# A change to a kernel

A Trainium2 kernel in raw Bass. Each change is traced through the code before it is run; then its result is given, and at the end why.

## The inputs

From the reference program:

~~~python
D_MODEL = 1024
BATCH = 1
SEQ = 512
DEPTH = 2
GRID_W = 64
CTX_LEN = 256
N_MIXERS = 2
RMS_EPS = 1e-6
RW_HEAD = 64
RW_WIDTH = D_MODEL
RW_HEADS = RW_WIDTH // RW_HEAD
W_LORA = 64
A_LORA = 64
RW_IN_COLS = 4 * RW_WIDTH + 2 * (W_LORA + A_LORA)
RW_MIX_COLS = 3 * RW_WIDTH + 2 * (W_LORA + A_LORA)
GN_EPS = 64e-5
DA_HEADS = 8
DA_HEAD = 64
DA_VHEAD = 2 * DA_HEAD
DA_QW = DA_HEADS * 2 * DA_HEAD
DA_VW = DA_HEADS * DA_VHEAD
DA_GW = DA_VW
DA_IN_COLS = 2 * DA_QW + DA_VW + DA_GW
SUBLN_EPS = 1e-5
ROPE_THETA = 10000.0
ROPE_FREQS = DA_HEAD // 4
Q_BLOCK = 128
N_A = (DEPTH + 1) // 2
N_B = DEPTH // 2
EPS = 1e-6
N_MOD = 9
GROUP_W = 256
MIX_W = 4 * GROUP_W
FNET_HEADS = 4
FNET_HD = GROUP_W // FNET_HEADS
MLA_HEADS = 4
QK_NOPE = 64
QK_ROPE = 32
AXIS_ROPE = QK_ROPE // 2
V_HD = 64
Q_RANK = 192
KV_RANK = 128
ROPE_BASE = 10000.0
SGU_HEADS = 4
SGU_HD = GROUP_W // SGU_HEADS
SGU_CHUNK = 128
POOL_WINDOWS = (2, 4, 8, 16)
POOL_GROUPS = len(POOL_WINDOWS)
D_FF = 2816
OFF_F = 0
def setup_inputs(seed=0):
    out = dict(first_inputs(seed))
    for name, value in second_inputs(seed + 1).items():
        if name != "x":
            out[name + "_2"] = value
    return out
def setup_inputs(seed=0):
    import zlib
    import numpy as np
    out = dict(_drawn_inputs(seed))
    spreads = {}
    factors = {'norm_g': 6.042,
     'rw_w2': 44.588,
     'rw_a0': 7.036,
     'rw_a2': 7.198,
     'rw_gn_g': 64.0,
     'rw_gn_b': 64.0,
     'da_qn': 42.377,
     'da_kn': 49.826,
     'da_lam': 8.0,
     'da_subln': 177.336,
     'ctx_2': 64.0,
     'c_ctx_2': 20.191,
     'g_ffn1_2': 21.368,
     'g_q_2': 200.0,
     'w_uq_2': 10.314,
     'g_kv_2': 200.0,
     'g_sgu_2': 29.208,
     'b_sgu_2': 200.0,
     's_pool_2': 22.52,
     'g_ffn2_2': 22.216,
     'rw_kk': 6.877,
     'b_ada_2': 8.0,
     'w13_ffn1_2': 4.157,
     'w2_ffn1_2': 4.194,
     'g_mix_2': 6.58,
     'w_in_2': 2.972,
     'w_fnet_2': 23.799,
     'w_ukv_2': 3.398,
     'w_sgu_2': 8.0,
     'w_pool_2': 8.0,
     'w_out_2': 2.939,
     'w13_ffn2_2': 4.161,
     'w2_ffn2_2': 4.17}
    for name, (base, spread) in spreads.items():
        noise = np.random.default_rng([zlib.crc32(name.encode()), seed]).standard_normal(out[name].shape)
        drawn = base * np.exp(spread * noise) if base else spread * noise
        out[name] = jnp.asarray(drawn.astype(out[name].dtype))
    for name, factor in factors.items():
        out[name] = (out[name] * factor).astype(out[name].dtype)
    return out
~~~

## The kernel

This version passes the check below. Parts that the changes do not touch are left out, as marked.

~~~python
import math
from contextlib import ExitStack
import concourse.bass as bass
import numpy as np
from concourse import mybir
from concourse.alu_op_type import AluOpType as ALU
F32 = mybir.dt.float32
F32R = mybir.dt.float32r
ACT = mybir.ActivationFunctionType
AX = mybir.AxisListType.X
P = 128
D = 1024
# ... lines 13 to 15 left out
T = LAT + CTX
# ... lines 17 to 89 left out
    for name, L in (("dft_lat", LAT), ("dft_ctx", CTX)):
# ... lines 91 to 97 left out
        for c0, L in BOTH:
# ... lines 99 to 104 left out
    out, at = {}, 0
# ... lines 106 to 121 left out
SIGNALS = (
    "ada_columns_taken", "ada_row_copied0", "ada_row_done0", "ada_tile_out0", "ada_transposed0", "ada_w_ready0",
    "ada_w_ready1", "am_done", "am_masked", "as_done", "as_ready", "attn_ready", "attn_t_ready", "attn_t_ready_act",
    "attn_t_ready_dve", "attn_transposed", "block_ready", "bonus_ready", "bonus_sum_done", "context_loaded",
# ... lines 126 to 128 left out
    "k_square_ready", "k_sum_done", "k_taken", "kv_copied", "kv_squares_ready", "lam_broadcast", "lam_exps",
# ... lines 130 to 135 left out
    "out_transposed", "pads_zeroed", "pair_done", "pair_params_ready", "pair_w_ready", "piece_done",
    "piece_taken_act", "piece_taken_dve", "pool_order", "pooled", "probs_ready", "proj_done", "pv_done", "pv_taken",
    "q_heads_ready", "q_heads_rotated", "q_projected", "q_squares_ready", "q_taken", "qk_normed", "qk_roped",
    "qk_rotated", "qk_std_ready", "qk_sums_done", "r_ready", "rate_gains_ready", "rates_ready", "residual_loaded",
    "rope_key_copied", "rope_key_ready", "rope_key_rotated", "rt_ready", "scan_done", "scores_done", "silu_ready",
    "silu_zeroed", "squares_added", "squares_ready", "state_ready", "streams_ready", "t_done", "t_ready",
    "tile0_out0", "tile_done0", "tm_ready", "tr_done", "u_copied", "v_blocks_copied", "v_blocks_done", "v_ready",
    "w_ready0", "w_ready1", "x_ready", "xz_done", "y2_done", "y2_ready", "y_done", "y_ready", "z_done", "z_masked",
)
SHARED = {
    "consts_loaded": "ada_columns_taken",
    "even_normed_ready": "ada_w_ready0",
    "first_w_ready0": "attn_ready",
    "first_w_ready1": "attn_transposed",
    "first_w_ready2": "max_ready",
    "first_w_ready3": "probs_ready",
    "g_full_ready0": "ada_row_copied0",
    "g_hi_ready0": "ada_row_done0",
    "g_lo_ready": "ada_tile_out0",
    "group_out0": "ada_transposed0",
    "half_gate_ready": "am_done",
    "lora_in_done": "pv_done",
    "lora_in_ready": "qk_normed",
    "odd_normed_ready": "qk_std_ready",
    "params_loaded": "qk_sums_done",
    "qk_rstd_broadcast": "pair_w_ready",
    "qk_rstd_ready": "norm_gain_ready",
    "silu_a_ready0": "am_masked",
    "stored": "squares_added",
    "tile0_out1": "dve_order",
    "tile1_out0": "norm_std_ready",
    "tile1_out1": "norm_sum_done",
    "tile_done1": "normed_ready",
    "vg_projected": "norm_rstd_broadcast",
    "vg_taken": "norm_rstd_ready",
    "w_hi_ready0": "as_done",
    "w_lo_ready0": "as_ready",
    "wkv_consts_loaded": "scores_done",
    "x_hi_ready": "block_ready",
    "x_lo_ready": "bonus_ready",
    "x_loaded": "ada_w_ready1",
# ... lines 177 to 182 stand in the diff
    "w_sums_made": "t_ready",
    "products_copied": "x_ready",
    "products_added": "u_copied",
}
class Signal:
    def __init__(self, nc, stack, name):
        self.h = stack.enter_context(nc.semaphore(name))
        self.name, self.base, self.per = name, 1, 1
    def at(self, i, k):
        return self.per * i + (self.base + k)
class Chain:
    def __init__(self, eng, own, i=0, before=()):
        self.eng, self.own, self.i, self.count = eng, own, i, dict(before)
    def mark(self, ins, sig=None):
        sig = sig or self.own
        ins.then_inc(sig.h, 1)
        self.count[sig] = self.count.get(sig, 0) + 1
        return sig
    def __call__(self, ins, sig=None):
        sig = self.mark(ins, sig)
        self.eng.wait_ge(sig.h, sig.at(self.i, self.count[sig]))
    def end(self, before={}):
        for sig, n in self.count.items():
            n -= before.get(sig, 0)
            assert n == sig.per, f"{sig.name}: {n} a turn, stated {sig.per}"
class RowNorm:
    def __init__(self, K, C, at, buf):
        self.K, self.C, self.at, self.buf = K, C, at, [b[:, 0:C] for b in buf]
        sig = K.sig
        self.sq_ready, self.acc_ready, self.sum_done = sig("squares_ready"), sig("squares_added"), sig("norm_sum_done")
        self.std_ready, self.rec_ready, self.rstd_done = sig("norm_std_ready"), sig("norm_rstd_ready"), sig("norm_rstd_broadcast")
        self.std, self.rec = K.small[:, 0:C // P], K.small[:, 8:8 + C // P]
    def square(self, act, k):
        if k > 2:
            act.wait_ge(self.acc_ready.h, self.acc_ready.at(0, k - 2))
        self.K.nc.scalar.activation(self.buf[k and 1 + k % 2], self.K.x3(self.K.X)[:, k, 0:self.C], ACT.Square).then_inc(self.sq_ready.h, 1)
    def add(self, dve, L, k):
        dve.wait_ge(self.sq_ready.h, self.sq_ready.at(0, k + 1))
        L(self.K.nc.vector.tensor_tensor(self.buf[0], self.buf[0], self.buf[1 + k % 2], ALU.add), self.acc_ready)
    def root(self, act):
        act.wait_ge(self.sum_done.h, self.sum_done.at(0, 1))
# ... lines 224 to 230 left out
        mm, PS, at = self.K.nc.tensor.matmul, self.K.PS, self.at
# ... lines 232 to 242 left out
class Kernel:
# ... lines 244 to 250 left out
        self.phase_at, _ = offsets(phase_tables())
# ... lines 252 to 281 left out
    def sig(self, name, per=1):
        s = self.signals[name]
        s.per = per
        return s
# ... lines 286 to 292 left out
        at, n = self.const_at[name]
        return self.consts[:, at:at + n]
    def par(self, name):
        at, n = PARAM_AT[name]
# ... lines 297 to 300 left out
        out, at = [], 0
# ... lines 302 to 314 left out
        U, _ = self.carve(self.rwkv_arena()[9], [3 * 772, 772])
# ... lines 316 to 324 left out
        bank = lambda b, n=512: PS[:, b * 512:b * 512 + n]
        row_bank, turn_bank, rstd_bank = bank(6, P), bank(7, P), 4
        mm, tt = nc.tensor.matmul, nc.vector.tensor_tensor
        sig = self.sig
# ... lines 329 to 470 left out
    def linear(self, name, x, segs, gate, C_norm, norm_at, also):
# ... lines 472 to 482 left out
        sig, mm = self.sig, nc.tensor.matmul
# ... lines 484 to 486 left out
        bank = lambda m, c0, n: PS[:, 2 * (m % 4) * 512 + c0:2 * (m % 4) * 512 + c0 + n]
        halves = lambda k: slice(2 * k, 2 * k + 2)
        with nc.Block() as block:
            @block.sync
            def _(sp):
# ... lines 492 to 496 left out
                for n, from_ in enumerate(also["next"]):
# ... lines 498 to 585 left out
    def ffn(self, layer, which, segs, m, gain, tag, following):
# ... lines 587 to 617 left out
        for kind, u in units:
# ... lines 619 to 621 left out
            elif kind == "g":
# ... lines 623 to 631 left out
        splits_at, nxt = [], RING
# ... lines 633 to 658 left out
        tt, stt, mm = nc.vector.tensor_tensor, nc.vector.scalar_tensor_tensor, nc.tensor.matmul
        bank = lambda b, n=H: PS[:, b * 512:b * 512 + n]
        spans = [(0, C)] if C <= 512 else [(0, H), (H, H)]
        sig = self.sig
# ... lines 663 to 683 left out
        with nc.Block() as block:
# ... lines 685 to 698 left out
            def _(pe):
# ... lines 700 to 725 left out
                def quarter(q):
# ... lines 727 to 731 left out
                    elif part == P2:
                        take_bank(b, u_made, 3 * s + 1)
                    elif part == P5:
                        take_bank(b, u_made, 3 * s + 3)
                    elif part == P3:
# ... lines 737 to 764 left out
                for q in order:
# ... lines 766 to 768 left out
                    elif u >= PLAIN:
                        quarter(q)
                    elif part == 0:
# ... lines 772 to 774 left out
            def _(act):
# ... lines 776 to 804 left out
                def after(n):
# ... lines 806 to 812 left out
                    elif strassen and part == P1:
# ... lines 814 to 819 left out
                    elif strassen and part == P6:
# ... lines 821 to 825 left out
                    elif strassen and part == P7:
# ... lines 827 to 829 left out
                    elif strassen and part == P4:
# ... lines 831 to 862 left out
            def _(dve):
# ... lines 864 to 904 left out
                def after(n):
# ... lines 906 to 914 left out
                    elif u < PLAIN and part >= 2:
                        done()
                        gated(u, part - 2, bank(bank_no("g", u, part)))
                    elif u >= PLAIN and part == P2:
# ... lines 919 to 921 left out
                    elif u >= PLAIN and part == P7:
# ... lines 923 to 925 left out
                    elif u >= PLAIN and part == P3:
# ... lines 927 to 1009 left out
    def rwkv(self):
# ... lines 1011 to 1020 left out
        LW = a[1].rearrange("p (j n) -> p j n", n=T)
        Gs, v, bon = (a[2], a[5]), a[3], (a[4], a[10])
        KR = a[6].rearrange("p (w d n) -> p w d n", w=2, n=T)
        Kt, Rt, kb, bb = KR[:, 0], KR[:, 1], two(a[7]), two(a[8])
        rest, W_, W2, spare = a[9], *self.carve(self.ring, [4096, 256, 6912])
        Wp = W_.rearrange("p (k n) -> p k n", n=512)
        U, past_u = self.carve(self.X, [3 * 772, 3828])
        U = U.rearrange("p (j n) -> p j n", n=772)
        tmp, r, k, kkn, aD, E2, sq = self.carve(rest, [772, T, T, T, 2 * T, 2 * NCH * 65, T])
        sw, Ls = self.carve(spare, [2 * T, 2 * T])
        E3, fac = self.carve(past_u, [2 * T, 2 * T])
        aD, sw, Ls, E3, fac = (two(t) for t in (aD, sw, Ls, E3, fac))
        E2 = E2.rearrange("p (d c n) -> p d c n", d=2, n=65)
        bp = sw[:, 0]
        with_own, without = (E2[:, 0, :, 1:65], E2[:, 1, :, 0:64]), (E2[:, 0, :, 0:64], E2[:, 1, :, 1:65])
        MK0, MK1, XR0, XR1, As0, Vt1 = self.carve(rest, 4 * [1536] + [768, 384])
        GK0, GK1, As1, Mst, Nall = self.carve(spare, 2 * [1536] + [768] + 2 * [1536])
        ZT0, ZT1, Vt0 = self.carve(past_u, 2 * [1536] + [384])
        Mst, Nall = (t.rearrange("p (c b d n) -> p c b d n", c=2, b=NB, d=2) for t in (Mst, Nall))
        MK = [t.rearrange("p (b h d w n) -> p b h d w n", b=3, h=2, d=2, w=2) for t in (MK0, MK1)]
        XR = [t.rearrange("p (b d w h n) -> p b d w h n", b=3, d=2, w=2, h=2) for t in (XR0, XR1)]
        As = [t.rearrange("p (h b d n) -> p h b d n", h=2, b=3, d=2) for t in (As0, As1)]
        GK = [t.rearrange("p (b d h x n) -> p b d h x n", b=3, d=2, h=2, x=2) for t in (GK0, GK1)]
        kbb = [t.rearrange("p (b x h n) -> p b x h n", b=3, x=4, h=2) for t in (ZT0, ZT1)]
        Zs = [t[:, 0:768].rearrange("p (c b d n) -> p c b d n", c=2, b=3, d=2) for t in (ZT0, ZT1)]
        Ts = [t[:, 768:1536].rearrange("p (b d c n) -> p b d c n", b=3, d=2, c=2) for t in (ZT0, ZT1)]
        Vt = [t.rearrange("p (b h n) -> p b h n", b=3, h=2) for t in (Vt0, Vt1)]
        EPc = [self.small[:, 400 + 24 * s:424 + 24 * s].rearrange("p (c b d) -> p c b d", c=2, d=2) for s in range(2)]
        kstd, krec, ostd, orec = (self.small[:, 448 + 12 * s:460 + 12 * s] for s in range(4))
        more = self.small[:, 64:64 + 56].rearrange("p (i n) -> p i n", n=7)
        pair = self.par("pair").rearrange("p (i n) -> p i n", n=12)
        bank = lambda b, n=512: PS[:, b * 512:b * 512 + n]
        banks2 = lambda b: PS[:, b * 512:b * 512 + 1024].rearrange("p (h n) -> p h n", n=512)
        half = lambda x: slice(HD * x, HD * x + HD)
        tok = lambda ch: slice(ch * CH, ch * CH + CH)
        bds = [(b, d) for b in range(3) for d in range(2)]
        tiles = [(x, y) for x in range(2) for y in range(2)]
        sig = self.sig
        w_ready, lw_ready, pads, more_ready = sig("pair_w_ready", 16), sig("lora_w_ready", 16), sig("pads_zeroed"), sig("pair_params_ready")
        proj_done, u_copied, gate_ready = sig("proj_done", 4), sig("u_copied", 3), sig("gate_silu_ready")
        lora_done, rates_ready, fac_ready = sig("lora_done", 4), sig("rates_ready", 4), sig("rate_gains_ready", 2)
        ls_ready, exp_ready = sig("log_decay_ready", 2), sig("exps_ready", 4)
# ... lines 1063 to 1069 stand in the diff
        t_done, t_ready = sig("t_done", 10), sig("t_ready", 10)
        tr_done, tm_ready = sig("tr_done", 6), sig("tm_ready", 6)
        hat_done, hat_ready = sig("hat_done", 4), sig("hat_ready", 4)
        g_done, g_ready = sig("g_done", 4), sig("g_ready", 2)
        y_done, y_ready, y2_done, y2_ready = sig("y_done", 4), sig("y_ready", 2), sig("y2_done", 4), sig("y2_ready", 2)
        mn_done, block_ready = sig("mn_done", 8), sig("block_ready", 2)
        o_done, o_copied, rt_ready, mk_summed = sig("o_done", 16), sig("o_copied", 2), sig("rt_ready", 2), sig("mk_summed", 2)
        scan_done, state_ready = sig("scan_done", 44), sig("state_ready", 22)
        oscan_done, o_ready, osum_done = sig("o_scan_done", 2), sig("o_ready"), sig("o_sum_done")
        o_centred, osq_ready, ovar_done, ostd_ready = sig("o_centred"), sig("o_square_ready"), sig("o_var_done"), sig("o_std_ready")
        orec_ready, obc_done, o_scaled = sig("o_rstd_ready"), sig("o_rstd_broadcast", 2), sig("o_scaled")
        pair_done = sig("pair_done")
        shifted_in, tanh_ready = sig("lora_shifted"), sig("lora_tanh_ready")
        ada_ready = [sig(f"ada_w_ready{s}", 16) for s in range(2)]
        rows_done, rows_copied, turned, cols_taken = sig("ada_row_done0", 4), sig("ada_row_copied0"), sig("ada_transposed0"), sig("ada_columns_taken")
        ada_added, back = sig("ada_tile_out0"), sig("residual_loaded", 32)
        ADA = 8
        ada_w = [t.rearrange("p (k n) -> p k n", n=512) for t in (W_, rest[:, 0:4096])]
        sil = self.small[:, 128:128 + 32 * KT].rearrange("p (k n) -> p k n", n=32)
        rows = spare[:, 0:2 * P].rearrange("p (s n) -> p s n", n=P)
        mods = self.mods[:, 32:96].rearrange("p (t c) -> p t c", c=2)
        U_in, tmp_in = self.carve(rest, [3 * 772, 772])
        U_in = U_in.rearrange("p (j n) -> p j n", n=772)
        X3 = self.x3(self.X)
        own = sig("dve_order")
        mm, tt, stt = nc.tensor.matmul, nc.vector.tensor_tensor, nc.vector.scalar_tensor_tensor
        steps = [(s, d) for s in range(1, NCH) for d in range(2)]
        am_bank = lambda e, j: 4 * e + (0, 2, 0)[j]
        K_, R_, V_, G_ = range(4)
        columns_of = {K_: 1, R_: 0, V_: 2, G_: 3}
        proj_bank = {K_: 6, R_: 4, V_: 6, G_: 4}
        lora_bank = lambda i, q: (2, 4, 2 if i else 0, 4 if i else 2)[q]
        with nc.Block() as block:
            @block.sync
            def _(sp):
                for i in range(PAIRS):
                    if i:
                        sp.wait_ge(proj_done.h, proj_done.at(i, 0))
                        sp.dma_start(Wp, self.dram["rw_pair"][i]).then_inc(w_ready.h, 16)
                        sp.wait_ge(lora_done.h, lora_done.at(i, 0))
                    sp.dma_start(W2, self.dram["rw_lora2"][i]).then_inc(lw_ready.h, 16)
# ... lines 1111 to 1113 left out
                for n in range(ADA):
                    if n == 1:
                        sp.wait_ge(o_done.h, o_done.at(PAIRS - 1, 16))
                    elif n:
# ... lines 1118 to 1125 left out
            def _(pool):
# ... lines 1127 to 1130 left out
                for i in range(PAIRS):
                    for e in range(2):
                        pool.wait_ge(am_masked.h, am_masked.at(i, 5 + e))
# ... lines 1134 to 1136 left out
            def _(pe):
# ... lines 1138 to 1173 left out
                def beside_scan(i, nxt, gn):
# ... lines 1175 to 1180 left out
                    else:
                        for m, us in enumerate(outputs(i)):
                            yield us
                            if m % 3 == 2:
                                yield next(keys)
# ... lines 1186 to 1203 left out
                    for _ in range(KT):
                        yield next(receptance)
# ... lines 1206 to 1224 left out
                    pe.wait_ge(bsq_ready.h, bsq_ready.at(nxt, 1))
                    yield from head_sum(6, bp, bsum_done)
# ... lines 1227 to 1262 left out
                def first_products(i, e, j):
                    ba = am_bank(e, j)
                    for q in range(4):
                        d, src, col = q % 2, (kb, bb)[q // 2], 128 * q
                        for h, c in tiles:
# ... lines 1268 to 1270 left out
                            if q == 3:
                                ins.then_inc(am_done.h, 1)
                def inverse_seed(i, e):
                    for n, (b, d) in enumerate(bds):
                        for h, c in tiles:
                            t = tok(2 * (3 * e + b) + c)
                            ins = mm(bank(4 * e + 2 + h)[half(c), n * CH:n * CH + CH], Kt[half(h), d, t], bb[half(h), d, t],
                                     start=True, stop=True)
                            if n == 5:
                                ins.then_inc(as_done.h, 1)
                def level_z(i, e):
                    for n, (b, d) in enumerate(bds):
                        for c, h in tiles:
                            ins = mm(bank(4 * e + c)[half(h), n * CH:n * CH + CH], As[e][half(c), h, b, d], XR[e][half(c), b, d, 0, h],
                                     start=True, stop=True)
                            if n == 5:
                                ins.then_inc(z_done.h, 1)
# ... lines 1288 to 1292 left out
                def level_xz(i, e):
                    for n, (b, d) in enumerate(bds):
                        for h, c in tiles:
                            ins = mm(bank(4 * e + h)[half(c), n * CH:n * CH + CH], Ts[e][half(h), b, d, c], Zs[e][half(h), c, b, d],
                                     start=True, stop=True)
                            if n == 5:
                                ins.then_inc(xz_done.h, 1)
# ... lines 1300 to 1304 left out
                def time_major_hats(i, e, bs, bnk):
                    for m, b in enumerate(bs):
                        sl = slice((3 * e + b) * P, (3 * e + b + 1) * P)
                        for n, src in enumerate((kb[:, 0, sl], kb[:, 1, sl], bb[:, 0, sl], bb[:, 1, sl])):
# ... lines 1309 to 1326 left out
                def transitions(i, e):
                    for n, (b, d) in enumerate(bds):
                        for c, h in tiles:
                            mm(bank(4 * e + c)[half(h), n * CH:n * CH + CH], GK[e][half(c), b, d, h, 1], kbb[e][half(c), b, 2 + d, h],
                               start=True, stop=True)
                        for c, h in tiles:
                            mm(bank(4 * e + 2 + c)[half(h), n * CH:n * CH + CH], kbb[e][half(c), b, d, h], Vt[e][half(c), b, h],
                               start=True, stop=False)
                        for c, h in tiles:
                            ins = mm(bank(4 * e + 2 + c)[half(h), n * CH:n * CH + CH], kbb[e][half(c), b, 2 + d, h],
                                     GK[e][half(c), b, d, h, 0], start=False, stop=True)
                            if n == 5:
                                ins.then_inc(mn_done.h, 1)
                def outputs(i):
                    for e in range(2):
                        pe.wait_ge(mk_summed.h, mk_summed.at(i, e + 1))
                        if e:
                            pe.wait_ge(o_copied.h, o_copied.at(i, 1))
                            pe.wait_ge(rt_ready.h, rt_ready.at(i, 1))
                        for b in range(3):
                            for c, h in tiles:
                                mm(bank(2 + c)[half(h), b * CH:b * CH + CH], Vt[e][half(c), b, h], MK[e][half(c), b, h, 0, 1],
                                   start=True, stop=False)
                            for d in range(2):
                                for c, h in tiles:
                                    ins = mm(bank(2 + c)[half(h), b * CH:b * CH + CH], GK[e][half(c), b, d, h, 0], XR[e][half(c), b, d, 1, h],
                                             start=False, stop=d == 1)
                                    if (b, d) == (2, 1):
                                        ins.then_inc(o_done.h, 1)
                            yield 0.35
                        for n, (b, d) in enumerate(bds):
                            for c, h in tiles:
                                ins = mm(bank(4 + c)[half(h), n * CH:n * CH + CH], GK[e][half(c), b, d, h, 1], XR[e][half(c), b, d, 1, h],
                                         start=True, stop=True)
                                if n == 5:
                                    ins.then_inc(o_done.h, 1)
                            yield 0.12
                def blocks_of(i):
                    pe.wait_ge(streams.h, streams.at(i, 1))
                    pe.wait_ge(gate_ready.h, gate_ready.at(i, 1))
                    for j in range(3):
# ... lines 1368 to 1373 stand in the diff
                        inverse_seed(i, e)
                    for l in range(5):
                        for e in range(2):
                            if l == 0:
                                pe.wait_ge(as_ready.h, as_ready.at(i, e + 1))
                            pe.wait_ge(x_ready.h, x_ready.at(i, 2 * l + e + 1))
                            level_z(i, e)
                            if 1 <= l <= 3:
                                pe.wait_ge(tm_ready.h, tm_ready.at(i, 2 * (l - 1) + e + 1))
                            if l == 4:
                                pe.wait_ge(g_ready.h, g_ready.at(i, e + 1))
                            level_t(i, e)
                        for e in range(2):
                            pe.wait_ge(z_masked.h, z_masked.at(i, 2 * l + e + 1))
                            pe.wait_ge(t_ready.h, t_ready.at(i, 2 * l + e + 1))
                            level_xz(i, e)
                            if l <= 2:
                                time_major(i, e, l)
                            if l == 3:
                                g_products(i, e)
                            if l == 4:
                                time_major_hats(i, e, (0, 1), 4 * e + 2)
                    for e in range(2):
                        pe.wait_ge(x_ready.h, x_ready.at(i, 10 + e + 1))
                        y_products(i, e, (0, 1), y_done)
                    for e in range(2):
                        pe.wait_ge(hat_ready.h, hat_ready.at(i, e + 1))
                        y_products(i, e, (2,), y2_done)
                        time_major_hats(i, e, (2,), 4 * e + 3)
                    for e in range(2):
                        pe.wait_ge(y_ready.h, y_ready.at(i, e + 1))
                        pe.wait_ge(y2_ready.h, y2_ready.at(i, e + 1))
# ... lines 1406 to 1413 stand in the diff
                        to, before = ORDER[d][s], ORDER[d][s - 1]
                        for h in range(2):
                            mm(bank(d)[half(h), 0:CH], Mst[half(h), to % 2, to // 2, d], Nall[half(h), before % 2, before // 2, d],
                               start=True, stop=True).then_inc(scan_done.h, 1)
                        owed += 1.55 if i + 1 < PAIRS else 0.8
                        while owed > 0:
                            owed -= next(fill, 3)
                    pe.wait_ge(state_ready.h, state_ready.at(i, 22))
                    for c in range(NCH):
                        ds_ = [d for d in range(2) if ORDER[d][0] != c]
                        for d in ds_:
                            before = ORDER[d][ORDER[d].index(c) - 1]
                            for h in range(2):
                                ins = mm(PS[half(h), CH * c:CH * c + CH], Nall[half(h), before % 2, before // 2, d], Rt[half(h), d, tok(c)],
                                         start=d == ds_[0], stop=d == ds_[-1])
                                if (c, d) == (NCH - 1, ds_[-1]):
                                    ins.then_inc(oscan_done.h, 1)
                    for _ in fill:
                        pass
                def last_norm(gn):
                    tile = lambda n: (*tile_rows(n), *tile_turn(n))
                    pe.wait_ge(o_ready.h, o_ready.at(gn, 1))
                    for _ in head_sum(2, Y[:, gn], osum_done):
                        pass
                    tile(5)
                    pe.wait_ge(osq_ready.h, osq_ready.at(gn, 1))
                    for _ in head_stats(2, sq, ovar_done):
                        pass
                    tile(6)
                    pe.wait_ge(orec_ready.h, orec_ready.at(gn, 1))
                    for _ in broadcast(2, orec, obc_done):
                        pass
                    tile(7)
                for _ in beside_scan(None, 0, None):
                    pass
                for i in range(PAIRS):
                    blocks_of(i)
                    scan_of(i, beside_scan(i, i + 1, i - 1 if i else None) if i + 1 < PAIRS else beside_last_scan(i))
                last_norm(PAIRS - 1)
            @block.scalar
            def _(act):
                def take_rows(n):
# ... lines 1456 to 1473 left out
                def streams_of(i, gn):
# ... lines 1475 to 1483 left out
                    for d in range(2):
                        act.wait_ge(ls_ready.h, ls_ready.at(i, d + 1))
                        nc.scalar.activation(with_own[d], chunks(Ls[:, d]), ACT.Exp, scale=-DECAY_C).then_inc(exp_ready.h, 1)
                        nc.scalar.activation(E3[:, d], Ls[:, d], ACT.Exp, scale=DECAY_C).then_inc(exp_ready.h, 1)
# ... lines 1488 to 1501 left out
                def blocks_of(i):
                    for e in range(2):
                        act.wait_ge(as_done.h, as_done.at(i, 4 * e + 4))
                        nc.scalar.copy(As[e].rearrange("p h b d n -> p h (b d n)"), banks2(4 * e + 2)[:, :, 0:384]).then_inc(as_ready.h, 1)
# ... lines 1506 to 1519 left out
                    def take_hats(e, b, n, bnk, m):
                        src, dst = banks2(bnk) if n == 2 else bank(bnk).unsqueeze(1), kbb[e][:, b:b + n]
                        act.wait_ge(hat_done.h, hat_done.at(i, m))
                        act.wait_ge(xz_done.h, xz_done.at(i, 32 + 4 * e + 4))
# ... lines 1524 to 1559 left out
            def _(dve):
# ... lines 1561 to 1585 left out
                def gated(gn, L):
                    L(stt(Y[:, gn], Y[:, gn], pair[:, gn, GNB:GNB + 1], bon[gn % 2], ALU.add, ALU.add))
# ... lines 1588 to 1595 left out
                def beside_scan(nxt, gn, L):
# ... lines 1597 to 1611 left out
                    yield 14
                    if gn is not None:
                        centre(gn, L)
                    yield 16
                    dve.wait_ge(fac_ready.h, fac_ready.at(nxt, 2))
                    L.mark(tt(fac[:, 0], fac[:, 0], k, ALU.mult))
                    L(tt(fac[:, 1], fac[:, 1], k, ALU.mult))
                    yield 18
                    dve.wait_ge(exp_ready.h, exp_ready.at(nxt, 4))
                    ends = E2[:, 0, :, 64], E2[:, 1, :, 0]
                    for d in range(2):
                        L.mark(nc.vector.tensor_copy(EPc[nxt % 2][:, :, :, d].rearrange("p c b -> p b c"), ends[d].rearrange("p (b c) -> p b c", c=2)))
                    yield 20
                    if gn is not None:
                        rstd(gn, L)
                    yield 21
                    shifted(nxt, R_, r, r_ready, L)
                    yield 22
                    L(tt(bp, fac[:, 0], fac[:, 1], ALU.add))
                    L(stt(bp, bp, pair[:, nxt, RKW:RKW + 1], r, ALU.mult, ALU.mult), bsq_ready)
                    yield 28
                    if gn is not None:
                        normalise(gn, L)
                    dve.wait_ge(kstd_ready.h, kstd_ready.at(nxt, 1))
                    L(nc.vector.reciprocal(krec, kstd), krec_ready)
                    yield 30
                    L.mark(tt(kb[:, 0], fac[:, 0], E3[:, 0], ALU.mult))
                    L.mark(tt(kb[:, 1], fac[:, 1], E3[:, 1], ALU.mult))
                    yield 32
                    if gn is not None:
                        gated(gn, L)
                    yield 34
                    shifted(nxt, V_, v, v_ready, L)
                    yield 36
                    dve.wait_ge(kbc_done.h, kbc_done.at(nxt, 2))
                    L(stt(kkn, k, pair[:, nxt, KKW:KKW + 1], bank(2, T), ALU.mult, ALU.mult), kkn_ready)
                    L.mark(tt(chunks(Kt[:, 0]), chunks(kkn), without[0], ALU.mult))
                    yield 38
                    L.mark(tt(chunks(Kt[:, 1]), chunks(kkn), without[1], ALU.mult))
                    L.mark(tt(bb[:, 0], aD[:, 0], kkn, ALU.mult))
                    yield 40
# ... lines 1653 to 1662 stand in the diff
                    receptance_terms(gn + 1, 0, L)
                    yield 4
                    receptance_terms(gn + 1, 1, L)
                    yield 7
                    centre(gn, L)
                    yield 11
                    rstd(gn, L)
                    yield 18
                    normalise(gn, L)
                    yield 21
                    gated(gn, L)
                def receptances(i, L):
                    for d in range(2):
                        L.mark(tt(chunks(Rt[:, d]), chunks(r), with_own[d], ALU.mult))
                def blocks_of(i, L):
                    heads = lambda m: m.unsqueeze(1).broadcast_to([P, 2, *m.shape[1:]])
                    for j in range(3):
                        for e in range(2):
                            dve.wait_ge(am_done.h, am_done.at(i, 4 * (2 * j + e) + 4))
                            src = banks2(am_bank(e, j))
                            L.mark(tt(MK[e][:, j].rearrange("p h d w n -> p h (d w n)"), src[:, :, 0:256], heads(mask_kb), ALU.mult))
                            L(tt(XR[e][:, j].rearrange("p d w h n -> p h (d w) n"), src[:, :, 256:512].rearrange("p h (x n) -> p h x n", n=CH),
                                 heads(mask_bb), ALU.mult), am_masked)
                            if j == 2:
                                X_ = XR[e].rearrange("p b d w h n -> p (b d) w h n")[:, :, 0]
                                L.mark(tt(X_, X_, eye.unsqueeze(1).unsqueeze(1).broadcast_to([P, 6, 2, CH]), ALU.add), x_ready)
                    for l in range(5):
                        for e in range(2):
                            dve.wait_ge(z_done.h, z_done.at(i, 4 * (2 * l + e) + 4))
                            L.mark(tt(Zs[e].rearrange("p c b d n -> p c b (d n)"), banks2(4 * e)[:, :, 0:384].rearrange("p c (b n) -> p c b n", b=3),
                                      levels[:, l].unsqueeze(1).unsqueeze(1).broadcast_to([P, 2, 3, 2 * CH]), ALU.mult), z_masked)
                        for e in range(2):
                            dve.wait_ge(xz_done.h, xz_done.at(i, 4 * (2 * l + e) + 4))
                            X_ = XR[e].rearrange("p b d w h n -> p h (b d) w n")[:, :, :, 0]
                            L.mark(tt(X_, X_, banks2(4 * e)[:, :, 0:384].rearrange("p h (x n) -> p h x n", n=CH), ALU.subtract), x_ready)
                    for e in range(2):
                        dve.wait_ge(y2_done.h, y2_done.at(i, 2 * e + 2))
                        L.mark(nc.vector.tensor_copy(GK[e][:, 2].rearrange("p d h x n -> p (d h x n)"), bank(4 * e + 2)), y2_ready)
                    for e in range(2):
                        dve.wait_ge(mn_done.h, mn_done.at(i, 4 * e + 4))
                        part = lambda t: t[:, :, 3 * e:3 * e + 3].rearrange("p c b d n -> p c (b d) n")
                        of = lambda b: banks2(b)[:, :, 0:384].rearrange("p c (x n) -> p c x n", n=CH)
                        L.mark(tt(part(Mst), of(4 * e), eye.unsqueeze(1).unsqueeze(1).broadcast_to([P, 2, 6, CH]), ALU.add))
                        ep = EPc[i % 2][:, :, 3 * e:3 * e + 3].rearrange("p c b d -> p c (b d)").unsqueeze(3).broadcast_to([P, 2, 6, CH])
                        L.mark(tt(part(Nall), of(4 * e + 2), ep, ALU.mult), block_ready)
                def scan_of(i, fill, L):
                    due = next(fill)
                    for n, (s, d) in enumerate(steps):
                        dve.wait_ge(scan_done.h, scan_done.at(i, 2 * n + 2))
                        c, b = ORDER[d][s] % 2, ORDER[d][s] // 2
                        L.mark(stt(Nall[:, c, b, d], bank(d)[:, 0:CH], EPc[i % 2][:, c, b, d:d + 1], Nall[:, c, b, d], ALU.mult, ALU.add), state_ready)
                        while due <= n:
                            due = next(fill, 99)
                    dve.wait_ge(o_copied.h, o_copied.at(i, 2))
                    dve.wait_ge(oscan_done.h, oscan_done.at(i, 2))
                    L(tt(Y[:, i], Y[:, i], bank(0, T), ALU.add), o_ready)
                    if i + 1 < PAIRS:
                        receptances(i + 1, L)
                    for _ in fill:
                        pass
                L = Chain(dve, own)
                derived_params(L)
                for j in range(2):
                    self.shift(L, U_in[:, j, :], tmp_in, LW[:, j, :], self.par("lora_mu")[:, j:j + 1])
                L.mark(nc.vector.tensor_copy(tmp_in[:, 0:1], tmp_in[:, 0:1]), shifted_in)
                for due in beside_scan(0, None, L):
                    if due == 28:
                        receptances(0, L)
                for i in range(PAIRS):
                    blocks_of(i, L)
                    scan_of(i, beside_scan(i + 1, i - 1 if i else None, L) if i + 1 < PAIRS else beside_last_scan(i - 1, L), L)
                centre(PAIRS - 1, L)
                rstd(PAIRS - 1, L)
                normalise(PAIRS - 1, L)
                gated(PAIRS - 1, L)
                dve.wait_ge(cols_taken.h, cols_taken.at(ADA - 1, 1))
                L(tt(mods, mods, self.par("ada_b")[:, 16:48].unsqueeze(2).broadcast_to([P, 4 * ADA, 2]), ALU.add), ada_added)
                self.advance(L.count[own], own)
        self.advance(1, pads, more_ready, shifted_in, tanh_ready, ada_added, back)
        self.advance(ADA // 2, *ada_ready)
# ... lines 1743 to 1749 stand in the diff
    def diff_attention(self, gain, shift, scale_by):
        nc, PS = self.nc, self.PS
        HN = self.x3(self.HN)
        blk, ones, ident, eps = (self.const(n) for n in ("head_ones", "ones", "ident", "eps"))
        rot = self.const("rot_da")
        lam_init = 0.8 - 0.6 * math.exp(-0.3 * 1)
        scale = HD ** -0.5
        QT, HEADS, QK_N = LAT // P, DA_HEADS, LAT + T
        Yf, rope, QKf, raw, sq, VGf, Pf, attn, AT, O, On, junk, lams, ada_w, rows = self.carve(
            self.arena, [8 * LAT, 2 * LAT, 2 * QK_N, QK_N, QK_N, 2 * 1280, 4 * T, 2 * T, 2 * T, LAT, LAT, P, 392, 4096, 2 * P])
        Y = Yf.rearrange("p (k n) -> p k n", n=LAT)
        cos, sin = rope[:, 0:LAT], rope[:, LAT:2 * LAT]
        part = lambda t: (t[:, 0:LAT], t[:, LAT:QK_N])
        QK = [part(QKf[:, s * QK_N:s * QK_N + QK_N]) for s in range(2)]
        raw, sq = part(raw), part(sq)
        VG = [VGf[:, s * 1280:s * 1280 + 1280] for s in range(2)]
        V = lambda i, t: VG[i % 2][:, 256 * t:256 * t + P] if t < QT else VG[i % 2][:, 1024 + P * (t - QT):1024 + P * (t - QT) + P]
        gates = lambda i: VG[i % 2][:, 0:1024].rearrange("p (t n) -> p t n", n=256)[:, :, P:2 * P]
        Pf = Pf.rearrange("p (s c n) -> p s c n", s=2, c=2)
        attn = attn.rearrange("p (s n) -> p s n", n=T)
        AT = AT.rearrange("p (s t n) -> p s t n", s=2, n=P)
        O, On = (t.rearrange("p (q n) -> p q n", n=P) for t in (O, On))
        W = [self.ring[:, s * 4096:s * 4096 + 4096].rearrange("p (k n) -> p k n", n=512) for s in range(2)]
        lamv, lprod, lrow = lams[0:1, 0:256], lams[0:1, 256:384], lams[0:1, 384:392]
        small = self.small
        std, rec, ssq, ostd, orec = small[:, 0:20], small[:, 20:40], small[:, 40:44], small[:, 44:48], small[:, 48:52]
        neg_lam, subln = small[:, 392:393], small[:, 393:394]
        stat = small[:, 400:400 + 64].rearrange("p (s q n) -> p s q n", s=2, n=8)
        bank = lambda b, n=512: PS[:, b * 512:b * 512 + n]
        ada_w = ada_w.rearrange("p (k n) -> p k n", n=512)
        rows = rows.rearrange("p (s n) -> p s n", n=P)
        sil = small[:, 128:128 + 32 * KT].rearrange("p (k n) -> p k n", n=32)
        mods2 = self.mods[:, 96:384].rearrange("p (t c) -> p t c", c=2)
        ada_bank = bank(5)[:, 384:512]
        EARLY, ADA = 4, 36
        half = lambda c: slice(HD * c, HD * c + HD)
        mm, tt, stt = nc.tensor.matmul, nc.vector.tensor_tensor, nc.vector.scalar_tensor_tensor
        sig = self.sig
        gain_ready, hat_ready, hn_ready = sig("da_gain_ready"), sig("da_hat_ready"), sig("da_normed_ready")
        lam_loaded, lam_sums, lam_exps, lam_row, lam_bc = sig("lam_loaded", 32), sig("lam_sums"), sig("lam_exps"), sig("lam_row"), sig("lam_broadcast")
        lam_ready = sig("lam_ready")
# ... lines 1791 to 1804 left out
        at, n_rope = self.phase_at["rope_da"]
        with nc.Block() as block:
# ... lines 1807 to 1830 left out
            def _(pe):
# ... lines 1832 to 1887 left out
                def transposes(i, q):
# ... lines 1889 to 1891 left out
                    elif i:
# ... lines 1893 to 1923 left out
                def pull(fill, us):
                    while us > 0:
                        us -= next(fill, 99)
                fill = projections(0)
                pull(fill, 10.2)
# ... lines 1929 to 1932 left out
                pull(fill, 6.8)
                ada_turn(0)
                ada_rows(1)
                pull(fill, 3)
# ... lines 1937 to 1942 left out
                pull(fill, 8)
# ... lines 1944 to 1947 left out
                pull(fill, 99)
                ada_turn(3)
                for i in range(HEADS):
                    last = i == HEADS - 1
                    fill = iter(()) if last else projections(i + 1)
                    scores(i, 0)
                    pull(fill, 6.8)
                    if i:
                        out_transposes(i - 1)
                    pull(fill, 3.4)
                    scores(i, 1)
                    transposes(i, 0)
                    pull(fill, 6.8)
# ... lines 1961 to 1963 left out
                    pull(fill, 5.6)
# ... lines 1965 to 1967 left out
                    pull(fill, 6.8)
# ... lines 1969 to 1974 left out
                    pull(fill, 3.4)
# ... lines 1976 to 1979 left out
                    pull(fill, 99)
# ... lines 1981 to 1985 left out
            def _(act):
# ... lines 1987 to 2014 left out
                def exps(i, q):
# ... lines 2016 to 2018 left out
                    elif i:
# ... lines 2020 to 2024 left out
                def take_attn(i, q):
# ... lines 2026 to 2028 left out
                    elif i:
# ... lines 2030 to 2057 left out
                nc.scalar.activation(lrow[:, 2:4], lrow[:, 0:2], ACT.Exp).then_inc(lam_exps.h, 1)
# ... lines 2059 to 2111 left out
            def _(dve):
# ... lines 2113 to 2133 left out
                def combine(i, q, L):
# ... lines 2135 to 2140 left out
                    elif i:
# ... lines 2142 to 2164 left out
                dve.wait_ge(lam_exps.h, lam_exps.at(0, 1))
# ... lines 2166 to 2187 left out
        self.advance(1, lam_loaded, lam_sums, lam_exps, lam_row, lam_bc, lam_ready)
# ... lines 2189 to 2215 left out
    def mix_slots(self, pieces, first, pairs):
        shares = [w for _, qt in pairs for w in ((1.0, 0.7) if qt < LAT // P else (0.5, 0.3))]
        total, slots, n, done, due = sum(p[3] for p in pieces[first:]), [], first, 0.0, 0.0
        for s, w in enumerate(shares):
            due += w / sum(shares) * total
# ... lines 2221 to 2227 left out
    def mixing(self, layer, last, gain, shift, scale, gate, following):
# ... lines 2229 to 2275 left out
        bank = lambda b, n=512: PS[:, b * 512:b * 512 + n]
        half = lambda c: slice(HD * c, HD * c + HD)
        qs = lambda qt: slice(qt * P, qt * P + P)
        mm, tt, stt = nc.tensor.matmul, nc.vector.tensor_tensor, nc.vector.scalar_tensor_tensor
# ... lines 2280 to 2286 left out
        in_a, in_b = self.mix_slots(pieces, sum(map(len, prep)), pairs)
        by_dve = ("f", "fw", "sg")
        taken = lambda n: sum((p[0] in by_dve) == (pieces[n][0] in by_dve) for p in pieces[:n + 1])
# ... lines 2290 to 2294 left out
        sig = self.sig
# ... lines 2296 to 2315 left out
        n_act = sum(p[0] not in by_dve for p in pieces)
        n_dve = len(pieces) - n_act
        piece_out = lambda n: (piece_v if pieces[n][0] in by_dve else piece_a, taken(n))
        with nc.Block() as block:
# ... lines 2320 to 2380 left out
            def _(pe):
# ... lines 2382 to 2530 left out
                pe.wait_ge(piece_a.h, piece_a.at(0, sum(p[0] not in by_dve for p in pieces)))
                pe.wait_ge(piece_v.h, piece_v.at(0, sum(p[0] in by_dve for p in pieces)))
# ... lines 2533 to 2547 left out
            def _(act):
                def split(s):
# ... lines 2550 to 2553 left out
                    elif 5 <= s < IN_TILES + 2:
                        act.wait_ge(piece_done.h, piece_done.at(0, number["w", w_order[s - 2], S - 1] + 1))
                    elif s >= IN_TILES + 2:
# ... lines 2557 to 2788 left out
def build(nc, dram):
    with ExitStack() as stack:
        K = Kernel(nc, stack, dram)
        mods = K.mods[:, :].rearrange("p (t c) -> p t c", c=2)
        with ExitStack() as scope:
# ... lines 2794 to 2801 left out
            K.linear("rw_out", Y, BOTH, m(0, 2), T, 2 * 512, {"first": heads, "next": []})
# ... lines 2803 to 2806 left out
            K.linear("da_out", Y, LATENT, m(1, 2), T, 6 * 512, {"first": [], "next": ffn_first(1, 0)})
# ... lines 2808 to 2904 left out
~~~

## The check

Each version is built for the chip and then run in the instruction-level simulator with its race detector on. The run must end, and the outputs must be finite and agree with the reference within bounds. A version can fail by a data race, a semaphore race, a deadlock, NaN or inf, wrong values, a read of memory that it has not written, or a refusal by the build. The simulator fills memory that was never written with NaN and refuses most reads of bytes that still belong to an earlier tile.

## Change 1, to the kernel above

~~~diff
--- before.py
+++ after.py
@@ -177,6 +177,7 @@
     "da_gain_ready": "hat_done",
     "da_hat_ready": "y_done",
     "da_normed_ready": "y2_done",
+    "bonus_taken": "lam_exps",
     "x_sums_made": "streams_ready",
     "x_sums_hi": "state_ready",
     "x_sums_lo": "scan_done",
@@ -1063,7 +1064,7 @@
         k_ready, r_ready, v_ready = sig("k_ready"), sig("r_ready"), sig("v_ready")
         ksq_ready, kss_done, kstd_ready = sig("k_square_ready"), sig("k_sum_done"), sig("k_norm_ready")
         krec_ready, kbc_done, kkn_ready = sig("k_rstd_ready"), sig("k_rstd_broadcast", 2), sig("k_normed")
-        bsq_ready, bsum_done, streams = sig("bonus_ready"), sig("bonus_sum_done"), sig("streams_ready")
+        bsq_ready, bsum_done, streams, bon_ready = sig("bonus_ready"), sig("bonus_sum_done"), sig("streams_ready"), sig("bonus_taken")
         am_done, am_masked = sig("am_done", 24), sig("am_masked", 6)
         as_done, as_ready = sig("as_done", 8), sig("as_ready", 2)
         x_ready, z_done, z_masked, xz_done = sig("x_ready", 12), sig("z_done", 40), sig("z_masked", 10), sig("xz_done", 40)
@@ -1368,6 +1369,8 @@
                         for e in range(2):
                             if j == 2:
                                 pe.wait_ge(am_masked.h, am_masked.at(i, e + 1))
+                            elif (j, e) == (1, 1):
+                                pe.wait_ge(bon_ready.h, bon_ready.at(i, 1))
                             first_products(i, e, j)
                     for e in range(2):
                         pe.wait_ge(am_masked.h, am_masked.at(i, 2 + e + 1))
@@ -1406,8 +1409,9 @@
                         pe.wait_ge(hat_ready.h, hat_ready.at(i, 2 + e + 1))
                         transitions(i, e)
                 def scan_of(i, fill):
+                    pe.wait_ge(block_ready.h, block_ready.at(i, 1))
+                    owed = -sum(next(fill) for _ in range(3))
                     pe.wait_ge(block_ready.h, block_ready.at(i, 2))
-                    owed = 0
                     for n, (s, d) in enumerate(steps):
                         if n >= 2:
                             pe.wait_ge(state_ready.h, state_ready.at(i, n - 1))
@@ -1653,10 +1657,10 @@
                     L(tt(bb[:, 1], aD[:, 1], kkn, ALU.mult))
                     L.mark(tt(bb[:, 0], bb[:, 0], E3[:, 0], ALU.mult))
                     yield 42
-                    L.mark(tt(bb[:, 1], bb[:, 1], E3[:, 1], ALU.mult))
+                    L.mark(tt(bb[:, 1], bb[:, 1], E3[:, 1], ALU.mult), streams)
                     yield 44
                     dve.wait_ge(bsum_done.h, bsum_done.at(nxt, 1))
-                    L(tt(bon[nxt % 2], bank(6, T), v, ALU.mult), streams)
+                    L(tt(bon[nxt % 2], bank(6, T), v, ALU.mult), bon_ready)
                     yield 44
                 def beside_last_scan(gn, L):
                     yield 2
@@ -1743,7 +1747,7 @@
         self.advance(ADA, rows_done, rows_copied, turned, cols_taken)
         self.advance(PAIRS, w_ready, lw_ready, proj_done, u_copied, gate_ready, lora_done, rates_ready, fac_ready, ls_ready,
                      exp_ready, k_ready, r_ready, v_ready, ksq_ready, kss_done, kstd_ready, krec_ready, kbc_done, kkn_ready,
-                     bsq_ready, bsum_done, streams, am_done, am_masked, as_done, as_ready, x_ready, z_done, z_masked, xz_done,
+                     bsq_ready, bsum_done, streams, bon_ready, am_done, am_masked, as_done, as_ready, x_ready, z_done, z_masked, xz_done,
                      t_done, t_ready, tr_done, tm_ready, hat_done, hat_ready, g_done, g_ready, y_done, y_ready, y2_done,
                      y2_ready, mn_done, block_ready, o_done, o_copied, rt_ready, mk_summed, scan_done, state_ready, oscan_done, o_ready,
                      osum_done, o_centred, osq_ready, ovar_done, ostd_ready, orec_ready, obc_done, o_scaled, pair_done)
~~~

### Trace

1. Hunks in order.
 - `SHARED` gains `"bonus_taken": "lam_exps"`.
 - `bon_ready` is made with per 1.
 - PE `blocks_of` waits on `bon_ready` at (j, e) == (1, 1).
 - PE `scan_of` waits for `block_ready` 1, takes three fill items, then waits for `block_ready` 2. `owed` starts at minus their sum.
 - On DVE, `streams` moves from the `bon` product to `bb[:, 1] * E3`, and the `bon` product now increments `bon_ready`.
 - `advance(PAIRS, ...)` gains `bon_ready`.

2. Can the alias clash? The whole of `SHARED` is printed, and no other entry maps to `lam_exps`. The printed uses of `lam_exps` are all in `diff_attention`: an ACT increment, a DVE wait and `advance(1, ...)`. `rwkv` is a separate phase. The pattern matches `"da_hat_ready": "y_done"`, whose base is also moved on by each phase. The code that builds the signal table is left out.

3. Do the counts agree? `at(i, k)` is per*i + base + k. In `rwkv` DVE increments `bon_ready` once per pair. The chain `L` has i = 0 and a running count, so pair 0 waits for base+1, pair 1 for base+2, and the last for base+PAIRS. PE waits `at(i, 1)`, which gives the same numbers. `advance(PAIRS, bon_ready)` then moves the base by PAIRS. `streams` still gets one increment per pair, now through `L.mark`. `own` loses one per pair, but it is advanced by `L.count[own]`, which is computed. These counts close.

4. Does `streams` still cover what PE reads? `first_products` reads `kb`, `bb` and, through KR, `Kt` and `Rt`.
 - `kb` is written at yield 28 to 30, `Kt` at 36 to 40, and `bb[:, 0] * E3` just before the signalled op.
 - The signalled op itself finishes `bb[:, 1]`.
 - The Trainium skill (TensorE page) gives VectorE's queue as strict FIFO, so an increment attached to the last of these follows the earlier ones.
 - The read of the first `bb[:, 1]` is covered by the `L(...)` wait on the line that makes it.

5. Is `Rt` written before the earlier signal? For pair 0, `receptances(0, L)` runs when due == 28, before yield 42. For a later pair, DVE `scan_of` pulls fill while due <= n, and n ends at 21. At n = 21 the due value 21 is pulled and 22 is returned, so pulling stops. Then come `o_ready`, `receptances(i + 1, L)` and only then the rest of the fill, which holds the `streams` op. The order survives the move.

6. Which PSUM banks can PE now overwrite while `bon` is still being made? `bank(6, T)` is 768 columns if T is the 512 + 256 that six 128-column tiles imply, so banks 6 and 7. `am_bank(e, j)` gives:
 - j = 0: 0 and 4, so pairs 0,1 and 4,5.
 - j = 1: 2 and 6, so pairs 2,3 and 6,7.
 - j = 2: 0 and 4 again.
 
 The first write of 6 or 7 is (1, 1), exactly where `pe.wait_ge(bon_ready.h, bon_ready.at(i, 1))` stands. The `elif` is reached, since j is 1 there. `inverse_seed` with e = 1 writes 6 and 7 later in PE order.

7. Do banks 0 to 5 have a reader that only the old signal covered? The DVE reads of bank 0 (`o_ready`) and bank 2 (`kkn`) precede the signalled op. The ACT gate work in bank 4 has the `gate_ready` wait, which stays. `kstd` and the exps are awaited by DVE earlier in its chain. Nothing printed lies between the old and new signal places except the `bsum_done` wait and the `bon` product.

8. Can SBUF be overwritten under the `bon` product? It reads `v` in `a[3]` and writes `bon`, in `a[4]` or `a[10]`. The reused areas `rest`, `spare` and `past_u` are written by DVE in `blocks_of`, after the `bon` product in program order. ACT writes `As` only after `as_done`, which PE reaches after `am_masked`; Pool waits on `am_masked` 5 and 6. `E3` is in `past_u`, but its last reader is the signalled op.

9. Is there a cycle? PE issues the bonus `head_sum` in its fill and drains that fill before `blocks_of`. DVE then needs only `bsum_done`, and the only wait that the change adds to PE in `blocks_of` is `bon_ready`. DVE's first `am_done` wait comes after the `bon` product, and PE can meanwhile finish (0,0), (0,1) and (1,0). No cycle forms.

10. What are the three early fill items? In `beside_scan` with i given, the first three come from `outputs(i)`: e = 0, b = 0, 1, 2, each `yield 0.35`. A key item comes only after m = 2, at the fourth pull. The three items write `bank(2 + c)`, so banks 2 and 3. DVE reads for e = 0 are `of(0)` (banks 0,1) and `of(2)` (banks 2,3), and the latter op carries `block_ready` 1. While DVE is on e = 1 it reads banks 4 to 7. There is no bank in common.

11. Are the operands of those items ready? They read `Vt[0]`, `MK[0]`, `GK[0]` and `XR[0]`. The `mk_summed.at(i, 1)` wait is inside `outputs`. `y_ready` and `y2_ready` were awaited for both e before the transitions. DVE's remaining e = 1 work writes only `Mst` and `Nall`, which these items do not touch. The third item raises `o_done` by 4, so ACT may copy banks 2 and 3 early; the bank 4,5 outputs start at item m = 3, behind `block_ready` 2.

12. Does the pacing shift? `owed` is -1.05, plus 1.55 is 0.5, so one more pull follows. Before, 1.55 less three pulls of 0.35 was also 0.5. From there both sequences agree, for example at a middle n. In the last pair 0.8 - 1.05 = -0.25, again the old value if its first items cost 0.35. The scan's first matmuls write banks 0 and 1 and still follow `block_ready` 2, which covers all of `Mst` and `Nall`.

13. For the last pair the fill is `beside_last_scan(i)`, whose body is left out. If its first three items were not `outputs`, a write to banks 4 to 7 could meet the DVE reads. The printed lines neither show nor suggest this.

14. Weighing: the riskiest new access is the first products in banks 6 and 7 against the DVE read of the bonus sum, closed by the `bon_ready` wait at (1, 1). Next is the early output in banks 2 and 3, closed by `block_ready` 1. What remains open is the unseen order in `beside_last_scan`. The forecast is that the version passes.

Verdict before the run: it passes the check (chance of passing: 85 in 100).

### Result

The version passed the check.

## Why change 1 passed

A near version deadlocked:

~~~text
DeadlockException: Deadlock detected!
simulate(): machine quiescent with 40 timeline(s) still parked — deadlock:
  core 0 I-12176: parked on SemWait { wait: SyncWait { sync_type: semaphore, id: 156, ant_name: Some("lora_done"), wait_mode: sem_ge_imm, wait_value: Some(6), wait_reg: None }, receive_overhead_ns: 8 }
  core 0 I-13138: parked on SemWait { wait: SyncWait { sync_type: semaphore, id: 222, ant_name: Some("scan_done"), wait_mode: sem_ge_imm, wait_value: Some(13), wait_reg: None }, receive_overhead_ns: 7 }
[cut]
~~~

From that version to this one:

~~~diff
--- before.py
+++ after.py
@@ -1411,8 +1411,6 @@
                 def scan_of(i, fill):
                     pe.wait_ge(block_ready.h, block_ready.at(i, 1))
-                    for _ in range(3):
-                        next(fill)
+                    owed = -sum(next(fill) for _ in range(3))
                     pe.wait_ge(block_ready.h, block_ready.at(i, 2))
-                    owed = 0
                     for n, (s, d) in enumerate(steps):
                         if n >= 2:
~~~

The place most exposed to breaking is the order in which the tensor engine mixes fill items with scan steps. A fill item may wait for vector work which the vector engine starts only at a stated step: `while due <= n: due = next(fill, 99)`, after its wait on `scan_done`. PE must therefore not run too far ahead in the fill. That rule comes from the code.

Here `owed = -sum(next(fill) for _ in range(3))` charges the three early items: -1.05 + 1.55 = 0.5, the same balance that three ordinary pulls leave. Afterwards, for every pair but the last, PE meets each fill wait at the scan step it did before. For the last pair that depends on the costs of the first items of `beside_last_scan`, which are left out.

The near version drew the three items free and set `owed = 0`, so the fill ran up to 1.05 ahead in later steps. Its message has one instruction parked on `scan_done` 13. If the base is 1, that is 2n + 2 = 12, so n = 5 of pair 0. Another is parked on `lora_done` 6, which is pair 1, first increment. Likely PE stood in a fill item, short of that `lora_done`, waiting for vector work due after step 5. The message is cut and much of the fill is left out, so PE's own wait is not shown.

On a chip. No chip run of this version is shown, and a pass in the simulator leaves that open.

The trace in hindsight. The decisive matter is in step 12, which computes the equal balances correctly (0.5, and -0.25 for the last pair if its first items cost 0.35) but treats them as pacing only. They are what keeps PE and DVE from waiting on each other. Step 9 tests a cycle only around the bonus product, and step 14 ranks bank overlaps first and leaves the scan cycle out.

Step 12's "so one more pull follows" is too exact: 0.5 forces at least one, and the fourth item is a key item whose cost is not printed. Step 4 misplaces `kb`: both of its products stand after `yield 30` and before `yield 32`, not at 28 to 30. They still precede the signalled op, so its conclusion holds. The other counts recheck. Steps 2 and 13 rest partly on left-out lines. The pass settles step 13's doubt about `beside_last_scan` for the simulator only.

To carry over. When work is pulled early from a generator that is interleaved with a two-engine scan, check that its cost is charged to the pacing counter. Otherwise a later item's wait can come before the scan step that lets the other engine satisfy it.
